# A change to a kernel

A Trainium2 kernel in raw Bass. Each change is traced through the code before it is run; then its result is given, and at the end why.

## The inputs

From the reference program:

~~~python
D_MODEL = 1024
BATCH = 1
SEQ = 2048
DEPTH = 2
GRID_W = 64
CTX_LEN = 256
N_EVEN = (DEPTH + 1) // 2
N_ODD = DEPTH // 2
EPS = 1e-6
GLA_HEADS = 4
GLA_DK = 64
GLA_DV = 128
GLA_GATE_RANK = 16
GLA_TAU = 16.0
GLA_CHUNK = 64
MLA_HEADS = 4
MLA_Q_RANK = 256
MLA_KV_RANK = 128
MLA_NOPE = 128
MLA_ROPE = 64
MLA_V = 128
ROPE_BASE = 10000.0
Q_BLOCK = 128
FOURIER_GROUPS = 4
FOURIER_GW = D_MODEL // FOURIER_GROUPS
D_FF = 2816
N_EXPERTS = 8
TOP_K = 2
D_FF_EXPERT = 3584
IN_SPLITS = (GLA_HEADS * GLA_DK, GLA_HEADS * GLA_DK, GLA_HEADS * GLA_DV, GLA_GATE_RANK, GLA_GATE_RANK,
             GLA_HEADS * GLA_DV, MLA_Q_RANK, MLA_KV_RANK, MLA_ROPE)
D_IN = (2 * GLA_HEADS * GLA_DK + 2 * GLA_HEADS * GLA_DV + 2 * GLA_GATE_RANK
        + MLA_Q_RANK + MLA_KV_RANK + MLA_ROPE)
MIX_WIDTH = GLA_HEADS * GLA_DV + MLA_HEADS * MLA_V
kernel_name = "hybrid_gla_mla_fnet_moe_dit"
~~~

The reference program's inputs, by name, type and shape:

~~~text
x: float32 [1, 2048, 1024]
c: float32 [1, 1024]
ctx: float32 [1, 256, 1024]
c_ctx: float32 [1024]
w_mod: float32 [2, 1024, 6144]
b_mod: float32 [2, 6144]
g_mix_pre: float32 [2, 1024]
g_mix_post: float32 [2, 1024]
g_ffn_pre: float32 [2, 1024]
g_ffn_post: float32 [2, 1024]
e_w_in: float32 [1, 1024, 2016]
e_w_gate_f: float32 [1, 16, 256]
e_b_gate_f: float32 [1, 256]
e_w_gate_b: float32 [1, 16, 256]
e_b_gate_b: float32 [1, 256]
e_gla_norm: float32 [1, 128]
e_q_norm: float32 [1, 256]
e_w_uq: float32 [1, 256, 768]
e_kv_norm: float32 [1, 128]
e_w_ukv: float32 [1, 128, 1024]
e_w_o: float32 [1, 1024, 1024]
e_w1: float32 [1, 1024, 2816]
e_w3: float32 [1, 1024, 2816]
e_w2: float32 [1, 2816, 1024]
o_w_o: float32 [1, 1024, 1024]
o_w_router: float32 [1, 1024, 8]
o_w1: float32 [1, 8, 1024, 3584]
o_w3: float32 [1, 8, 1024, 3584]
o_w2: float32 [1, 8, 3584, 1024]
~~~

## The kernel

This version passes the check below. Parts that the changes do not touch are left out, as marked.

~~~python
from contextlib import ExitStack
import numpy as np
import concourse.bass as bass
from concourse import mybir
F32 = mybir.dt.float32
U32 = mybir.dt.uint32
I32 = mybir.dt.int32
ALU = mybir.AluOpType
ACT = mybir.ActivationFunctionType
AXX = mybir.AxisListType.X
P = 128
BANK = 512
D = 1024
KD = D // P
SEQ = 2048
# ... lines 16 to 18 left out
NA = NT + NC
EPS = 1e-6
HEADS = 4
DK, DV = 64, 128
RANK = 16
QR, KVR, ROPE, NOPE = 256, 128, 64, 128
# ... lines 25 to 41 left out
    def sbuf(self, name, shape, dt=F32):
        return self.ctx.enter_context(self.nc.sbuf_tensor(f"{self.name}_{name}", shape, dt))
    def psum(self, name, shape, dt=F32):
        return self.ctx.enter_context(self.nc.psum_tensor(f"{self.name}_{name}", shape, dt))
    def sem(self, name):
        handle = self.ctx.enter_context(self.nc.semaphore(f"{self.name}_{name}"))
        self.numbers.append(handle.num)
        return handle
# ... lines 50 to 53 left out
def enter(nc, cc, w_mod, b_mod, g_mix_pre, g_ffn_pre, g_mix_post, g_ffn_post, src, w, dst, ident_d, cols_d, gate_d):
    NB = 4
    blocks = [(b * BANK, min(D_IN, (b + 1) * BANK)) for b in range(NB)]
    WIDE = 4 * BANK
# ... lines 58 to 64 left out
    with ExitStack() as ctx:
        m = Memory(nc, ctx, "en")
        W = m.sbuf("w", [P, KD, D_IN])
# ... lines 68 to 72 left out
        ACC = m.sbuf("acc", [P, 2, WIDE])
        onesP = m.sbuf("onesP", [P, 32])
        B = m.sbuf("b", [1, 2, WIDE])
# ... lines 76 to 102 left out
        ht_a, ht_v, banks_done, banks_a, banks_v = (m.sem(n) for n in ("ht_a", "ht_v", "banks_done", "banks_a", "banks_v"))
# ... lines 104 to 110 left out
        def _(sp):
            def chunk(c):
# ... lines 113 to 118 left out
                if k == 0:
                    if grp >= 2:
                        sp.wait_ge(row_done, grp - 1)
                    sp.dma_start(B[:, grp % 2], bm[l][:, q * WIDE:(q + 1) * WIDE]).then_inc(b_in[grp % 2], 16)
# ... lines 123 to 170 left out
        def _(pe):
# ... lines 172 to 210 left out
            def transposes(n):
                pe.wait_ge(xn_done, n + 1)
                if n:
                    pe.wait_ge(ht_a, n)
                    pe.wait_ge(ht_v, n)
# ... lines 216 to 218 left out
            def bank(n, b):
                a, z = blocks[b] if n >= NC else NEEDED[b]
                if n:
                    pe.wait_ge(banks_v if b % 2 else banks_a, 2 * (n - 1) + b // 2 + 1)
                for k in range(KD):
                    last = nc.tensor.matmul(psO[:, b, 0:z - a], HT[:, n % 2, k], W[:, k, a:z], start=k == 0, stop=k == KD - 1)
                last.then_inc(banks_done, 1)
# ... lines 226 to 229 left out
            for n in range(NA):
                pe.wait_ge(ht_a, n + 1)
                pe.wait_ge(ht_v, n + 1)
# ... lines 233 to 244 left out
        def _(act):
# ... lines 246 to 255 left out
            def front(n):
# ... lines 257 to 263 left out
                last.then_inc(ht_a, 1)
            def bank(n, b):
                a, z = blocks[b] if n >= NC else NEEDED[b]
                if n == 0 and b == 0:
                    act.wait_ge(o_cleared, 1)
                act.wait_ge(banks_done, NB * n + b + 1)
                if n >= 2 and b == 0:
                    act.wait_ge(o_stored[n % 2], 16 * (n // 2))
                nc.scalar.activation(O[:, n % 2, a:z], psO[:, b, 0:z - a], ACT.Copy).then_inc(banks_a, 1)
# ... lines 273 to 293 left out
        def _(dve):
# ... lines 295 to 333 left out
            def front(n):
# ... lines 335 to 341 left out
                last.then_inc(ht_v, 1)
            def weigh(c):
                grp, k = c // KD, c % KD
                dve.wait_ge(c_in[c % RING], 16 * (c // RING + 1))
                if k == 0:
                    dve.wait_ge(sil_done, 1)
                    dve.wait_ge(row_done, max(1, grp - 1))
                    last = nc.vector.tensor_scalar(ACC[:, grp % 2], CH[:, c % RING], SIL[:, k, 0:1], None, ALU.mult)
                else:
                    dve.wait_ge(chunk_added, c - KD)
                    last = nc.vector.scalar_tensor_tensor(ACC[:, grp % 2], CH[:, c % RING], SIL[:, k, 0:1], ACC[:, grp % 2], ALU.mult, ALU.add)
                last.then_inc(chunk_added, 1)
            def bank(n, b):
                a, z = blocks[b] if n >= NC else NEEDED[b]
                if n == 0 and b == 1:
                    dve.wait_ge(o_cleared, 1)
                dve.wait_ge(banks_done, NB * n + b + 1)
                if n >= 2 and b == 1:
                    dve.wait_ge(o_stored[n % 2], 16 * (n // 2))
                nc.vector.tensor_copy(O[:, n % 2, a:z], psO[:, b, 0:z - a]).then_inc(banks_v, 1)
# ... lines 362 to 377 left out
def dense(nc, mix_d, w_o, x0_d, gate0, cols, w1, w3, w2, gate1, x1_d, x2_d, ident_d, HX, clear):
    F = w1.shape[2]
    FW = 2 * P
    FC = F // FW
    NB = SEQ // BANK
    TB = BANK // P
    HB = BANK // 2
    HK = KD // 2
# ... lines 386 to 392 stand in the diff
    U2, U3, U4, C22, C12, C21 = range(1, 7)
    with ExitStack() as ctx:
        m = Memory(nc, ctx, "de")
        BIG = m.sbuf("big", [P, NT, D])
        TX = m.sbuf("tx", [P, 3, HK * HB])
        WR = m.sbuf("wr", [P, WRING, KD, FW])
# ... lines 399 to 404 stand in the diff
        eps = m.sbuf("eps", [P, 1])
        PS = m.psum("ps", [P, 8, BANK])
        YA = HX
        WO = BIG[:, 0:KD]
        MIX = [BIG[:, 8 + s] for s in range(2)]
# ... lines 410 to 418 stand in the diff
        XT = [HX[:, TB * p:TB * (p + 1)].rearrange("p t n -> p (t n)").rearrange("p (k n) -> p k n", k=KD) for p in range(NB)]
        n_clear = clear[0].shape[0] // P
# ... lines 421 to 428 left out
        sq_x0, root_x0, inv_x0, normed0, xt_done, ht_a, ht_v = (
            m.sem(n) for n in ("sq_x0", "root_x0", "inv_x0", "normed0", "xt_done", "ht_a", "ht_v"))
        w_in = [m.sem(f"w_in{s}") for s in range(WRING)]
# ... lines 432 to 437 stand in the diff
        sq_x, root_x, inv_x, normed = (m.sem(n) for n in ("sq_x", "root_x", "inv_x", "normed"))
        block = ctx.enter_context(nc.Block())
# ... lines 440 to 443 left out
        def rx(t):
            return BIG[:, 12 + t % RING] if t < NT - 1 else TX[:, 0]
        def settled_beside(n, lag):
            i = n % FC - 1 - lag
# ... lines 448 to 453 stand in the diff
        def _(sp):
            def load_mix(n):
# ... lines 456 to 466 left out
            def load_w(u):
                if u >= 2 * N:
                    return
                if u >= WRING:
                    sp.wait_ge(prod_done, PROD * (u - WRING + 1))
                sp.dma_start(WR[:, u % WRING], (w1v, w3v)[u % 2][u // 2 % FC]).then_inc(w_in[u % WRING], 16)
            def load_w2(n):
# ... lines 474 to 480 stand in the diff
                    sp.wait_ge(prod_done, PROD * 2 * N)
                elif t >= RING:
# ... lines 483 to 513 left out
            for n in range(N):
# ... lines 515 to 521 left out
                t = settled_beside(n, 1)
                if t is not None:
                    store_x2(t)
                t = settled_beside(n, 3)
                if t is not None and t + RING < NT - 1:
# ... lines 527 to 530 left out
            for t in range(NT - TB, NT):
# ... lines 532 to 535 left out
        def _(pe):
            pe.wait_ge(ident_in, 16)
            def turn_mix(n):
# ... lines 539 to 542 left out
                for k in range(KD):
                    last = nc.tensor.transpose(PS[:, k // 4, k % 4 * P:(k % 4 + 1) * P], MIX[n % 2][:, k * P:(k + 1) * P], ident[:, :])
                last.then_inc(mt_done, 1)
            def project_mix(n):
# ... lines 547 to 550 left out
                for h in range(2):
                    if n == 0:
                        pe.wait_ge(wo_in[h], 16)
                    for k in range(KD):
                        last = nc.tensor.matmul(PS[:, o_bank(n) + h], HM[n % 2][:, k], WO[:, k, h * BANK:(h + 1) * BANK],
                                                start=k == 0, stop=k == KD - 1)
                last.then_inc(o_done, 1)
            def turn_x(n):
# ... lines 559 to 561 left out
                elif n:
                    pe.wait_ge(ht_a, n)
                    pe.wait_ge(ht_v, n)
                for k in range(KD):
                    last = nc.tensor.transpose(PS[:, turn_bank(n) + k // 4, k % 4 * P:(k % 4 + 1) * P], XN[n % 2][:, k * P:(k + 1) * P], ident[:, :])
                last.then_inc(xt_done, 1)
            def up(u):
                n, w, s, p = u // 2, u % 2, u % WRING, u // 2 // FC
                def product(at, left, right, start=True):
                    for k in range(HK):
                        last = nc.tensor.matmul(PS[:, at, 0:HB], left[:, k], right[:, k], start=start and k == 0, stop=k == HK - 1, skip_group_check=not start)
                    last.then_inc(prod_done, 1)
                pe.wait_ge(w_in[s], 16 * (u // WRING + 1))
                if u % (2 * FC) == 0:
                    pe.wait_ge(ht_a, min(TB * (p + 1), NT))
                    pe.wait_ge(ht_v, min(TB * (p + 1), NT))
                if u:
                    pe.wait_ge(comb, COMB * (u - 1) + C22)
# ... lines 580 to 592 stand in the diff
                pe.wait_ge(q_done, u + 1)
                product(u % 2, quarter(s, 0, 1), tokens(p, 1, 0), start=False)
                if w:
# ... lines 596 to 623 stand in the diff
                    turn_mix(n + 1)
                project_mix(n)
                if n:
                    turn_x(n - 1)
            up(0)
            turn_x(NT - 1)
# ... lines 630 to 637 stand in the diff
            act.wait_ge(eps_set, 1)
            def take_mix(n):
                act.wait_ge(mt_done, n + 1)
                if n >= 2:
                    act.wait_ge(o_done, n - 1)
                nc.scalar.activation(HM[n % 2][:, 4:8], PS[:, 1].rearrange("p (k n) -> p k n", k=4), ACT.Copy).then_inc(hm_a, 1)
            def norm_o(n):
# ... lines 645 to 647 left out
                nc.scalar.activation(XN[n % 2].rearrange("p (h n) -> p h n", h=2), PS[:, o_bank(n):o_bank(n) + 2], ACT.Square,
# ... lines 649 to 656 left out
            def modulate(n):
                act.wait_ge(xt_done, n + 1)
                act.wait_ge(const_in, 32)
                for k in range(4, 8):
                    last = nc.scalar.activation(XT[n // TB][:, k, n % TB * P:(n % TB + 1) * P], PS[:, turn_bank(n) + 1, (k - 4) * P:(k - 3) * P],
                                                ACT.Identity, bias=mod[:, 0, k:k + 1], scale=mod[:, 1, k:k + 1])
                last.then_inc(ht_a, 1)
            def keep(u):
                n, w = u // 2, u % 2
                act.wait_ge(prod_done, PROD * u + P1)
                if w == 0 and n:
                    act.wait_ge(a_done, MULT * (n - 1) + 1)
                if w == 1 and n:
                    act.wait_ge(comb, COMB * (u - 2) + U2)
                nc.scalar.activation(TMP[:, w, 0], PS[:, u % 2, 0:HB], ACT.Copy).then_inc(q_done, 1)
            def silu(u):
                act.wait_ge(prod_done, PROD * u + P2)
                act.wait_ge(comb, COMB * u + U2)
                nc.scalar.activation(TMP[:, 0, 0], PS[:, u % 2, 0:HB], ACT.Silu).then_inc(s_done, 1)
                for q, made in ((3, C22), (1, C12), (2, C21)):
# ... lines 677 to 683 stand in the diff
                nc.scalar.activation(junk, YA[:, t], ACT.Square, accum_out=stat[:, 1, 0, t:t + 1]).then_inc(sq_y, 1)
                act.wait_ge(sq_y, t + 1)
                nc.scalar.activation(stat[:, 1, 1, t:t + 1], stat[:, 1, 0, t:t + 1], ACT.Sqrt, bias=eps[:, 0:1], scale=1.0 / D).then_inc(root_y, 1)
            def norm_x(t):
                act.wait_ge(summed, t + 1)
                nc.scalar.activation(junk, rx(t), ACT.Square, accum_out=stat[:, 1, 3, t:t + 1]).then_inc(sq_x, 1)
                act.wait_ge(sq_x, t + 1)
                nc.scalar.activation(stat[:, 1, 4, t:t + 1], stat[:, 1, 3, t:t + 1], ACT.Sqrt, bias=eps[:, 0:1], scale=1.0 / D).then_inc(root_x, 1)
# ... lines 692 to 701 left out
            for n in range(N):
                if n:
                    keep(2 * n)
# ... lines 705 to 717 stand in the diff
                    norm_y(t + 1)
                norm_x(t)
        @block.vector
        def _(dve):
            nc.vector.memset(eps[:, :], EPS).then_inc(eps_set, 1)
            def take_mix(n):
# ... lines 724 to 726 left out
                nc.vector.tensor_copy(HM[n % 2][:, 0:4], PS[:, 0].rearrange("p (k n) -> p k n", k=4)).then_inc(hm_v, 1)
            def add_x0(n):
# ... lines 729 to 732 left out
                nc.vector.scalar_tensor_tensor(XN[n % 2].rearrange("p (h n) -> p h n", h=2), PS[:, o_bank(n):o_bank(n) + 2],
# ... lines 734 to 743 left out
            def modulate(n):
                dve.wait_ge(xt_done, n + 1)
                for k in range(4):
# ... lines 747 to 784 stand in the diff
                nc.vector.tensor_tensor(T[:, 3], PS[:, 1 - u % 2, 0:HB], T[:, 2], ALU.add).then_inc(comb, 1)
# ... lines 786 to 791 stand in the diff
                if w:
                    made(C12)
                    hidden(3, 0, 1, 1, T[:, 1])
                product(P4)
                nc.vector.tensor_tensor(T[:, 2], T[:, 2], PS[:, 3, 0:HB], ALU.subtract).then_inc(comb, 1)
# ... lines 797 to 814 stand in the diff
                dve.wait_ge(inv_y, t + 1)
                nc.vector.scalar_tensor_tensor(YA[:, t], YA[:, t], stat[:, 1, 2, t:t + 1], G[:, :], ALU.mult, ALU.mult).then_inc(scaled, 1)
                dve.wait_ge(scaled, t + 1)
                dve.wait_ge(x1_in[t % RING], 16 * (t // RING + 1))
                nc.vector.tensor_tensor(rx(t), rx(t), YA[:, t], ALU.add).then_inc(summed, 1)
            def norm_x(t):
                dve.wait_ge(root_x, t + 1)
                nc.vector.reciprocal(stat[:, 1, 5, t:t + 1], stat[:, 1, 4, t:t + 1]).then_inc(inv_x, 1)
                dve.wait_ge(inv_x, t + 1)
                nc.vector.tensor_scalar(YA[:, t], rx(t), stat[:, 1, 5, t:t + 1], None, ALU.mult).then_inc(normed, 1)
            take_mix(0)
            for n in range(NT):
                if n + 1 < NT:
                    take_mix(n + 1)
                add_x0(n)
# ... lines 830 to 844 stand in the diff
                if t is not None:
                    add_x(t)
# ... lines 847 to 854 stand in the diff
                if t + 1 < NT:
                    add_x(t + 1)
                norm_x(t)
            dve.wait_ge(normed, NT)
        @block.gpsimd
        def _(pool):
            pool.memset(ZERO[:, :], 0.0).then_inc(zero_set, 1)
            pool.wait_ge(zero_set, 1)
            def weight_sums(u):
                w, s = u % 2, u % WRING
                pool.wait_ge(w_in[s], 16 * (u // WRING + 1))
                if u >= 2:
                    pool.wait_ge(prod_done, PROD * (u - 1))
                else:
                    pool.wait_ge((mt_done, o_done)[u], NT)
                A11, A12, A21, A22 = (quarter(s, i, j) for i in range(2) for j in range(2))
                nc.gpsimd.tensor_tensor(SM[w][:, 0], A11, A21, ALU.subtract).then_inc(w_sums, 1)
                pool.wait_ge(w_sums, SUMS * u + S3)
                nc.gpsimd.tensor_tensor(A21, A21, A22, ALU.add).then_inc(w_sums, 1)
                pool.wait_ge(w_sums, SUMS * u + S1)
# ... lines 875 to 883 stand in the diff
def mla_prepare(nc, proj_d, q_norm, kv_norm, rope_tok, ident_d, ckvT, krT, ckv, cqT):
    W = D_IN - COL_CQ
    KV, KR = COL_CKV - COL_CQ, COL_KR - COL_CQ
    RING = 4
    with ExitStack() as ctx:
# ... lines 889 to 891 left out
        N = m.sbuf("n", [P, 2, QR])
# ... lines 893 to 948 left out
        def _(dve):
            nc.vector.memset(eps[:, :], EPS).then_inc(eps_set, 1)
            dve.wait_ge(const_in, 48)
            def normalise(n):
# ... lines 953 to 967 left out
                nc.vector.tensor_scalar(N[:, s], x[:, 0:QR], stat[:, n, 4:5], None, ALU.mult)
# ... lines 969 to 993 left out
def mla_attend(nc, w_uqT, w_uq_rope, w_ukT, w_ukv, rope_feat, ident_d, ckvT, krT, ckv, cqT, mix_d, w2_d, wt_d):
# ... lines 995 to 1005 left out
    HB = BANK // 2
    FC = w2_d.shape[1] // (2 * P)
    PIECES = NE * FC * 2
    PER_T = PIECES // NT
    with ExitStack() as ctx:
# ... lines 1011 to 1022 left out
        MX = m.sbuf("mx", [P, HEADS * DV])
# ... lines 1024 to 1026 left out
        BR = m.sbuf("br", [P, RING, 2, 2, HB])
# ... lines 1028 to 1057 left out
        def _(sp):
# ... lines 1059 to 1079 left out
            for t in range(NT):
# ... lines 1081 to 1086 left out
                sp.dma_start(rows(mix_d[:, HEADS * DV:2 * HEADS * DV], t), MX[:, :]).then_inc(m_out, 16)
# ... lines 1088 to 1091 left out
        def _(pool):
            for i in range(PIECES):
                s = i % RING
                B11, B12, B21, B22 = (BR[:, s, h, c] for h in range(2) for c in range(2))
# ... lines 1096 to 1098 left out
                nc.gpsimd.tensor_tensor(BT[:, s, 0], B12, B11, ALU.subtract).then_inc(bt_made, 1)
                nc.gpsimd.tensor_tensor(BT[:, s, 2], B22, B12, ALU.subtract).then_inc(bt_made, 1)
                pool.wait_ge(bt_made, 4 * i + 1)
                nc.gpsimd.tensor_tensor(BT[:, s, 1], B22, BT[:, s, 0], ALU.subtract).then_inc(bt_made, 1)
                pool.wait_ge(bt_made, 4 * i + 3)
                nc.gpsimd.tensor_tensor(BT[:, s, 3], BT[:, s, 1], B21, ALU.subtract).then_inc(bt_made, 1)
# ... lines 1105 to 1273 left out
def gla(nc, proj_d, w_gate, b_gate, cum_d, rest_d, mask_d, ident_d, g, mix_d):
    C = P // 2
    QK = HEADS * DK
    W = HEADS * DV
# ... lines 1278 to 1287 left out
    with ExitStack() as ctx:
# ... lines 1289 to 1303 left out
        S = m.sbuf("s", [P, 2 * NA, HEADS, DV])
# ... lines 1305 to 1330 left out
        rooted, inverted, gained, mixed, stored = (m.sem(n) for n in ("rooted", "inverted", "gained", "mixed", "stored"))
# ... lines 1332 to 1338 left out
        def _(sp):
# ... lines 1340 to 1362 left out
            for i, t in enumerate(backward):
                if i == 0:
                    sp.wait_ge(d_done, NA)
                if i >= NR:
                    sp.wait_ge(mixed, i - NR + 1)
                    sp.dma_start(rows(mix_d[:, 0:W], backward[i - NR] - NC), O[:, backward[i - NR] - NC]).then_inc(stored, 16)
                sp.dma_start(R[:, i % NR], rows(proj_d[:, COL_R:COL_CQ], t)).then_inc(r_in[i % NR], 16)
            for i in range(NT - NR, NT):
                sp.wait_ge(mixed, i + 1)
# ... lines 1372 to 1483 left out
        def _(act):
# ... lines 1485 to 1502 left out
            def take(t):
# ... lines 1504 to 1506 left out
                nc.scalar.activation(S[C:P, b:b + 2].rearrange("p c h v -> p c (h v)"), psS[C:P, :], ACT.Copy).then_inc(ds_out, 1)
# ... lines 1508 to 1534 left out
        def _(dve):
# ... lines 1536 to 1538 left out
            def gates(t):
# ... lines 1540 to 1548 left out
                nc.vector.scalar_tensor_tensor(LA[:, grp % 2, j], NEG[:, j], 2.0, psU[:, :], ALU.mult, ALU.subtract).then_inc(u_out, 1)
# ... lines 1550 to 1610 left out
            def add(i):
                ps, o = psS if i % 2 else psT, O[:, backward[i] - NC]
                dve.wait_ge(outer_done, i + 1)
                nc.vector.tensor_tensor(o, o, ps[:, 0], ALU.add).then_inc(summed, 1)
# ... lines 1615 to 1665 left out
def fourier(nc, HX, tw1_d, tw2_d, dft_d, alt_d, wa_d, wb_d, x_d, order_d, gate, cols_mix, cols, w_router, iota_d, tri_d, ones_d, rows_d, level_d, x_out, xs_d,
# ... lines 1667 to 1675 left out
    with ExitStack() as ctx:
# ... lines 1677 to 1707 left out
        TMP = m.sbuf("tmp", [P, 2, 2, NE])
# ... lines 1709 to 1722 left out
        H = [HX[:, 4 * j:4 * j + 4] for j in range(4)]
# ... lines 1724 to 1735 left out
        a_done, at_out, al_out = m.sem("a_done"), m.sem("at_out"), m.sem("al_out")
# ... lines 1737 to 1739 left out
        sq_x, root_x, inv_x, normed, tr_done, ht_a, ht_v = (m.sem(n) for n in ("sq_x", "root_x", "inv_x", "normed", "tr_done", "ht_a", "ht_v"))
# ... lines 1741 to 1809 left out
            def bank():
                n = count[0]
                count[0] += 1
                return n
# ... lines 1814 to 2240 left out
NE = 8
UNIT = 32
HALVES = (128, 144, 176, 224)
NS = len(HALVES)
LIST = 32
JOBS = LIST - 1
# ... lines 2247 to 2265 left out
def finish(nc, ys_d, POS, GK, x_d, order_d, gate, out):
    DEPTH = 6
    with ExitStack() as ctx:
# ... lines 2269 to 2280 left out
        first, mixed, squared, rooted, inverted, scaled, summed = (
# ... lines 2282 to 2325 left out
        def _(dve):
            nc.vector.memset(eps[:, :], EPS).then_inc(eps_set, 1)
            dve.wait_ge(const_in, 16)
            def mix(t):
                s = t % DEPTH
                dve.wait_ge(first, t + 1)
                nc.vector.scalar_tensor_tensor(Y[:, s, 1], Y[:, s, 1], GK[:, 1, t:t + 1], Y[:, s, 0], ALU.mult, ALU.add).then_inc(mixed, 1)
# ... lines 2333 to 2344 left out
def experts(nc, xs_d, cols, ident_d, w1, w3, w2, wt, CT, GG, GK, ys_d):
    F = w1.shape[2]
    FW = 2 * P
    FC = F // FW
    HK = KD // 2
    HM = max(HALVES)
    TILES = -(-2 * HM // P)
    LOW = 7
    YW = (2 * HM - 2 * P) * D // P
    TURNS = {FC - 4: tuple(range(TILES)), FC - 3: tuple(range(TILES, 2 * TILES))}
    with ExitStack() as ctx:
# ... lines 2356 to 2361 left out
        YA = m.sbuf("ya", [P, 2 * YW])
        YM = m.sbuf("ym", [P, LOW, BANK])
        YO = m.sbuf("yo", [P, 2, 2, BANK])
        SA = m.sbuf("sa", [P, 3, P])
        W1 = m.sbuf("w1", [P, 2, KD, FW])
        W3 = m.sbuf("w3", [P, 2, KD, FW])
        W2 = m.sbuf("w2", [P, 2, 2, D])
        WT = m.sbuf("wt", [P, 2, 4, BANK])
        SM = m.sbuf("sm", [P, 2, 3, HK, P])
        TMP = m.sbuf("tmp", [P, 2, 4, HM])
        A = m.sbuf("a", [P, 2, 2 * HM])
        PS = m.psum("ps", [P, 8, BANK])
        const_in, share, share_made = (m.sem(n) for n in ("const_in", "share", "share_made"))
        passed_sp, passed_pool, passed_act, passed_pe, passed_dve = (m.sem(n) for n in ("passed_sp", "passed_pool", "passed_act", "passed_pe", "passed_dve"))
        w1_in, w3_in, w2_in = ([m.sem(f"{n}{s}") for s in range(2)] for n in ("w1_in", "w3_in", "w2_in"))
        x_in, tr_done, half_a, half_v, t_made = (m.sem(n) for n in ("x_in", "tr_done", "half_a", "half_v", "t_made"))
# ... lines 2378 to 2383 left out
        y_done, y_added = ([m.sem(f"{n}{t}") for t in range(len(HALVES))] for n in ("y_done", "y_added"))
        stored, y_free = m.sem("stored"), m.sem("y_free")
        left, mixed, c_made = m.sem("left"), m.sem("mixed"), m.sem("c_made")
# ... lines 2387 to 2405 left out
        def quarter(W, s, i, j):
            return W[:, s, j * HK:(j + 1) * HK, i * P:(i + 1) * P]
        @block.sync
        def _(sp):
# ... lines 2410 to 2431 left out
            for t, h in enumerate(HALVES):
                n, ahead = sized(sp, t)
                per, job = counts(h)
                with sp.Fori(0, n) as i:
# ... lines 2436 to 2468 left out
                    y0 = sp.snap(((j & 1) * YW).with_bounds(min_val=0, max_val=YW))
                    wide = [p for p in outs(h) if p[0] == 1 and p[3] == 0]
                    tails = [p for p in outs(h) if p[0] > 1]
                    pieces = 2 + len(wide) + len(tails)
# ... lines 2473 to 2499 left out
        def _(pool):
            def weight_sums(u, s, w, pairs):
                W, ready = ((W1, w1_in), (W3, w3_in))[w]
                pool.wait_ge(ready[s], pairs * 16 + 16)
                pool.wait_ge(prod["p3"], u + 1)
                A11, A12, A21, A22 = (quarter(W, s, i, j) for i in range(2) for j in range(2))
                nc.gpsimd.tensor_tensor(SM[:, w, 0], A11, A21, ALU.subtract).then_inc(sums["s3"], 1)
                pool.wait_ge(sums["s3"], u + 1)
                nc.gpsimd.tensor_tensor(A21, A21, A22, ALU.add).then_inc(sums["s1"], 1)
                pool.wait_ge(sums["s1"], u + 1)
                nc.gpsimd.tensor_tensor(SM[:, w, 1], A21, A11, ALU.subtract).then_inc(sums["s2"], 1)
                pool.wait_ge(sums["s2"], u + 1)
                nc.gpsimd.tensor_tensor(SM[:, w, 2], A12, SM[:, w, 1], ALU.subtract).then_inc(sums["s4"], 1)
            def left_sums(i, j, f, t, h):
                per, job = counts(h)
                pool.wait_ge(a_second, j * FC + (f + 2))
                if not isinstance(f, int) or f:
                    pool.wait_ge(y_done[t], i * job + f * per)
                done = (j * (FC - 1) + f) * 4
                A11, A21, A12, A22 = (A[:, b, r * P:(r + 1) * P] for b in range(2) for r in range(2))
                nc.gpsimd.tensor_tensor(SA[:, 1], A11, A21, ALU.subtract).then_inc(left, 1)
                pool.wait_ge(left, done + 1)
                nc.gpsimd.tensor_tensor(A21, A21, A22, ALU.add).then_inc(left, 1)
                pool.wait_ge(left, done + 2)
                nc.gpsimd.tensor_tensor(SA[:, 0], A21, A11, ALU.subtract).then_inc(left, 1)
                pool.wait_ge(left, done + 3)
                nc.gpsimd.tensor_tensor(SA[:, 2], A12, SA[:, 0], ALU.subtract).then_inc(left, 1)
            def recombine(i, j, t, h):
                per, job = counts(h)
                M1, M2, M3, M4, M5, M6, M7 = (YM[:, q] for q in range(LOW))
# ... lines 2530 to 2564 left out
        def _(pe):
# ... lines 2566 to 2582 left out
            for t, h in enumerate(HALVES):
# ... lines 2584 to 2589 left out
                with pe.Fori(0, n) as i:
                    j = pe.snap((i + ahead).with_bounds(min_val=0, max_val=JOBS))
                    at = side(pe, j)
                    def tokens(a, b):
                        return [XT[:, bass.ds(at, 1), a * HK + k, b * h:(b + 1) * h].rearrange("p a n -> p (a n)") for k in range(HK)]
                    def token_sum(q):
                        return [TX[:, bass.ds(at, 1), q, k, 0:h].rearrange("p a n -> p (a n)") for k in range(HK)]
                    def up(g, s, w, hooks):
                        W, u = (W1, W3)[w], g * 2 + w
                        def product(name, bank, left, right, start=True):
                            for k in range(HK):
                                last = nc.tensor.matmul(PS[:, bank, 0:h], left[:, k], right[k], start=start and k == 0, stop=k == HK - 1,
                                                        skip_group_check=not start)
                            last.then_inc(prod[name], 1)
# ... lines 2604 to 2627 left out
                    def lower(f, s, pair):
                        plain = isinstance(f, int) and f == FC - 1
                        g = j * FC + f
                        B = [[W2[:, s, b, c * BANK:(c + 1) * BANK] for c in range(2)] for b in range(2)]
                        A11, S1, A12, A22 = (A[:, b, r * P:(r + 1) * P] for b in range(2) for r in range(2))
                        S2, S3, S4 = (SA[:, q] for q in range(3))
# ... lines 2634 to 2641 left out
                        def bank(o):
                            if o < 3:
                                pe.wait_ge(y_added[t], first + 1)
                            else:
                                pe.wait_ge(y_added[t], first + (o - 1))
                            return 4 + o % 3
# ... lines 2648 to 2756 left out
                def quarter(a, b, k):
                    cols_b = bass.ds(half, HM) if b else slice(0, HM)
                    return XT[:, pick, a * HK + k, cols_b].rearrange("p a n -> p (a n)")
                def out(q, k):
                    return TX[:, pick, q, k].rearrange("p a n -> p (a n)")
                def made(part):
                    k = part % HK
                    if step == 0 and part < HK:
                        last = nc.vector.tensor_tensor(out(0, k), quarter(0, 1, k), quarter(0, 0, k), ALU.subtract)
                        if k == HK - 1:
                            last.then_inc(a_part, 1)
                    elif step == 0:
                        nc.vector.tensor_tensor(out(2, k), quarter(1, 1, k), quarter(0, 1, k), ALU.subtract)
                    elif part < HK:
                        if k == 0:
                            dve.wait_ge(a_part, j * 2 + 1)
                        last = nc.vector.tensor_tensor(out(1, k), quarter(1, 1, k), out(0, k), ALU.subtract)
                        if k == HK - 1:
                            last.then_inc(a_part, 1)
                    else:
                        if k == 0:
                            dve.wait_ge(a_part, j * 2 + 2)
                        last = nc.vector.tensor_tensor(out(3, k), out(1, k), quarter(1, 0, k), ALU.subtract)
                        if k == HK - 1:
                            last.then_inc(t_made, 1)
# ... lines 2782 to 2806 left out
                        def product(name):
                            dve.wait_ge(prod[name], u + (3 if name == "p3" else 1))
# ... lines 2809 to 2886 left out
def build(nc, a, out):
# ... lines 2888 to 2892 left out
    mix = scratch("mix", [SEQ, D])
# ... lines 2894 to 2897 left out
    wt = nc.dram_tensor("wt", [NE, a["o_w2"].shape[1] // (2 * P), P, 4, BANK], F32).ap()
# ... lines 2899 to 2909 left out
    with ExitStack() as ctx:
# ... lines 2911 to 2914 left out
        with ExitStack() as inner:
            HX = Memory(nc, inner, "hx").sbuf("h", [P, NT, D])
# ... lines 2917 to 2946 left out
    S = np.concatenate([-sin[:, :q], sin[:, :q], -sin[:, q:], sin[:, q:]], 1).astype(f)
# ... lines 2948 to 2951 left out
    for d, upto, after in (("f", j <= i, j > i), ("b", j >= i, j < i)):
# ... lines 2953 to 3018 left out
~~~

## The check

Each version is built for the chip and then run in the instruction-level simulator with its race detector on. The run must end, and the outputs must be finite and agree with the reference within bounds. A version can fail by a data race, a semaphore race, a deadlock, NaN or inf, wrong values, a read of memory that it has not written, or a refusal by the build. The simulator fills memory that was never written with NaN and refuses most reads of bytes that still belong to an earlier tile. The race detector takes semaphore waits and drains, with what follows from them, as order. Queue order serves between TensorE's matmuls and transposes, except in the row-tile case below; on another engine it does not order a compute instruction's write after an earlier compute instruction's read, whatever the distance. It also counts as data races, when nothing orders them, two engines on one PSUM bank and 32-partition quadrant, reads included; two matmuls from different row tiles of one tiling mode into one bank and quadrant; and two Pool instructions in which different Q7 cores both read or both write the same 16 partitions, the cores being counted from each operand's start partition. A wait on an engine's compute instruction covers its earlier compute instructions. Most reads of SBUF or PSUM bytes last written under another tensor's name are refused, padding included.

## Change 1, to the kernel above

~~~diff
--- before.py
+++ after.py
@@ -386,7 +386,10 @@
     N = FC * NB
     RING = 3
     WRING = 3
-    PER = TB * 2
+    PAIRS = TB // 2
+    LOW = 7
+    PER = PAIRS * LOW
+    LSUMS, RSUMS = 4, 4
     PROD, SUMS, COMB, MULT = 7, 4, 6, 4
     P1, P6, P7, P2, P5, P3, P4 = range(1, 8)
     S3, S1, S2, S4 = range(1, 5)
@@ -399,6 +402,8 @@
         W2 = m.sbuf("w2", [P, 2, 2, D])
         G = m.sbuf("g", [P, D])
         ZERO = m.sbuf("zero", [P, D])
+        MX = m.sbuf("mx", [P, PER - 2 * TB, BANK])
+        SA = m.sbuf("sa", [P, 3, PAIRS, P])
         ident = m.sbuf("ident", [P, P])
         mod = m.sbuf("mod", [P, 2, KD])
         stat = m.sbuf("stat", [P, 2, 6, NT])
@@ -410,9 +415,11 @@
         HM = [BIG[:, 10 + s].rearrange("p (k n) -> p k n", k=KD) for s in range(2)]
         X0 = [BIG[:, 12 + s] for s in range(2)]
         XN = [BIG[:, 14 + s] for s in range(2)]
-        ACC = BIG[:, 0:TB]
+        ACC = [BIG[:, q // 2, q % 2 * BANK:(q % 2 + 1) * BANK] for q in range(2 * TB)] + [MX[:, q] for q in range(PER - 2 * TB)]
+        WT = [BIG[:, 5, BANK:D], BIG[:, 9, BANK:D], BIG[:, 7, 0:BANK]]
         SM = [BIG[:, at:at + 2].rearrange("p a n -> p (a n)")[:, 0:3 * HK * P].rearrange("p (s k n) -> p s k n", s=3, k=HK) for at in (8, 4)]
-        A = BIG[:, 6:8].rearrange("p b (h n) -> p b h n", h=2)
+        A = BIG[:, 6].rearrange("p (h n) -> p h n", h=2)
+        AV = A.rearrange("p h (r t n) -> p h t r n", t=2, n=P)
         TMP = BIG[:, 10:12].rearrange("p w (q n) -> p w q n", q=4)
         junk = BIG[:, 15]
         TXv = [TX[:, s].rearrange("p (k n) -> p k n", k=HK) for s in range(3)]
@@ -432,6 +439,7 @@
         w2_in = [m.sem(f"w2_in{s}") for s in range(2)]
         w_sums, t_made, prod_done, q_done, comb = (m.sem(n) for n in ("w_sums", "t_made", "prod_done", "q_done", "comb"))
         s_done, a_done, y_done, y_added = (m.sem(n) for n in ("s_done", "a_done", "y_done", "y_added"))
+        a_sums, w2_sums, y_mixed, y_whole = (m.sem(n) for n in ("a_sums", "w2_sums", "y_mixed", "y_whole"))
         x1_in = [m.sem(f"x1_in{s}") for s in range(RING)]
         x2_stored = [m.sem(f"x2_stored{s}") for s in range(RING)]
         sq_y, root_y, inv_y, scaled, summed = (m.sem(n) for n in ("sq_y", "root_y", "inv_y", "scaled", "summed"))
@@ -448,6 +456,26 @@
             return (n // FC - 1) * TB + i if n >= FC and 0 <= i < TB else None
         def quarter(s, i, j):
             return WR[:, s, j * HK:(j + 1) * HK, i * P:(i + 1) * P]
+        def plain(n):
+            return n % FC == FC - 1
+        def whole(n):
+            return n // FC * ((FC - 1) * PER + 2 * TB) + n % FC * PER
+        def nth_sums(n):
+            return n - n // FC
+        def mix(eng, ops, p, r):
+            M1, M2, M3, M4, M5, M6, M7 = (ACC[r * LOW + q] for q in range(LOW))
+            y0, y1 = (YA[:, p * TB + 2 * r + t] for t in range(2))
+            mixed, pieces = (p * PAIRS + r) * 3, (p * PAIRS + r) * 4
+            ops.tensor_tensor(M6, M1, M6, ALU.add).then_inc(y_mixed, 1)
+            ops.tensor_tensor(y0[:, 0:BANK], M1, M2, ALU.add).then_inc(y_whole, 1)
+            eng.wait_ge(y_mixed, mixed + 1)
+            ops.tensor_tensor(M7, M6, M7, ALU.add).then_inc(y_mixed, 1)
+            eng.wait_ge(y_whole, pieces + 1)
+            ops.tensor_tensor(M1, M6, M5, ALU.add).then_inc(y_mixed, 1)
+            eng.wait_ge(y_mixed, mixed + 3)
+            ops.tensor_tensor(y0[:, BANK:D], M1, M3, ALU.add).then_inc(y_whole, 1)
+            ops.tensor_tensor(y1[:, 0:BANK], M7, M4, ALU.subtract).then_inc(y_whole, 1)
+            ops.tensor_tensor(y1[:, BANK:D], M7, M5, ALU.add).then_inc(y_whole, 1)
         def tokens(p, i, j):
             return XT[p][:, i * HK:(i + 1) * HK, j * HB:(j + 1) * HB]
         @block.sync
@@ -474,7 +502,7 @@
                 if n >= N:
                     return
                 if n >= 2:
-                    sp.wait_ge(y_done, PER * (n - 1))
+                    sp.wait_ge(y_done, whole(n - 1))
                 sp.dma_start(W2[:, n % 2], w2v[n % FC]).then_inc(w2_in[n % 2], 16)
             def load_x1(t):
                 if t == NT - 1:
@@ -580,13 +608,13 @@
                 product(u % 2, quarter(s, 0, 0), tokens(p, 0, 0))
                 pe.wait_ge(w_sums, SUMS * u + S2)
                 if u % (2 * FC) == 0:
-                    pe.wait_ge(t_made, 4 * (p + 1))
+                    pe.wait_ge(t_made, 4 * p + 3)
                 if u:
                     pe.wait_ge(comb, COMB * (u - 1) + C12)
                 else:
                     pe.wait_ge(ht_a, NT - 1)
                     pe.wait_ge(ht_v, NT - 1)
-                product(2, SM[w][:, 1], TXv[1])
+                product(2, SM[w][:, 1], TXv[1 - p % 2])
                 if u:
                     pe.wait_ge(comb, COMB * (u - 1) + C21)
                 product(3, SM[w][:, 0], tokens(p, 0, 1))
@@ -596,28 +624,42 @@
                     pe.wait_ge(s_done, MULT * n + 1)
                 elif u:
                     pe.wait_ge(a_done, MULT * (n - 1) + 1)
-                product(1 - u % 2, quarter(s, 1, 0), TXv[0])
+                product(1 - u % 2, quarter(s, 1, 0), TXv[p % 2])
                 pe.wait_ge(comb, COMB * u + U2)
                 pe.wait_ge(w_sums, SUMS * u + S4)
                 product(2, SM[w][:, 2], tokens(p, 1, 1))
                 pe.wait_ge(comb, COMB * u + U3)
+                if u % (2 * FC) == 0:
+                    pe.wait_ge(t_made, 4 * (p + 1))
                 product(3, quarter(s, 1, 1), TXv[2])
             def down(n):
-                pe.wait_ge(a_done, MULT * (n + 1))
-                pe.wait_ge(w2_in[n % 2], 16 * (n // 2 + 1))
-                for j in range(PER):
-                    i = n * PER + j
+                B = [[W2[:, n % 2, f, h * BANK:(h + 1) * BANK] for h in range(2)] for f in range(2)]
+                def bank(i):
                     if i >= 4:
                         pe.wait_ge(y_added, i - 3)
                     else:
                         pe.wait_ge(scaled0, NT)
                         pe.wait_ge(ht_a, NT)
                         pe.wait_ge(ht_v, NT)
-                    t, h = j // 2, j % 2
-                    for f in range(2):
-                        last = nc.tensor.matmul(PS[:, 4 + i % 4], A[:, n % 2, f, t * P:(t + 1) * P], W2[:, n % 2, f, h * BANK:(h + 1) * BANK],
-                                                start=f == 0, stop=f == 1)
-                    last.then_inc(y_done, 1)
+                    return PS[:, 4 + i % 4]
+                pe.wait_ge(w2_in[n % 2], 16 * (n // 2 + 1))
+                if plain(n):
+                    pe.wait_ge(a_done, MULT * (n + 1))
+                    for j in range(2 * TB):
+                        t, h = j // 2, j % 2
+                        out = bank(whole(n) + j)
+                        for f in range(2):
+                            last = nc.tensor.matmul(out, A[:, f, t * P:(t + 1) * P], B[f][h], start=f == 0, stop=f == 1)
+                        last.then_inc(y_done, 1)
+                    return
+                pe.wait_ge(a_sums, LSUMS * (nth_sums(n) + 1))
+                pe.wait_ge(w2_sums, RSUMS * (nth_sums(n) + 1))
+                for r in range(PAIRS):
+                    A11, A12, S1, A22 = AV[:, 0, 0, r], AV[:, 1, 0, r], AV[:, 0, 1, r], AV[:, 1, 1, r]
+                    S2, S3, S4 = (SA[:, q, r] for q in range(3))
+                    for q, (left, right) in enumerate(((A11, B[0][0]), (A12, B[1][0]), (S4, B[1][1]), (A22, WT[2]), (S1, WT[0]), (S2, WT[1]), (S3, B[0][1]))):
+                        out = bank(whole(n) + r * LOW + q)
+                        nc.tensor.matmul(out, left, right, start=True, stop=True).then_inc(y_done, 1)
             turn_mix(0)
             for n in range(NT):
                 if n + 1 < NT:
@@ -630,8 +672,8 @@
             up(1)
             for n in range(1, N):
                 up(2 * n)
+                down(n - 1)
                 up(2 * n + 1)
-                down(n - 1)
             down(N - 1)
         @block.scalar
         def _(act):
@@ -677,7 +719,7 @@
                     act.wait_ge(comb, COMB * u + made)
                     nc.scalar.activation(TMP[:, 0, q], TMP[:, 0, q], ACT.Silu).then_inc(s_done, 1)
             def norm_y(t):
-                act.wait_ge(y_added, ((t // TB + 1) * FC - 1) * PER + (t % TB + 1) * 2)
+                act.wait_ge(y_added, whole((t // TB + 1) * FC) - 2 * TB + 2 * (t % TB) + 2)
                 if t:
                     act.wait_ge(sq_y, t)
                     act.wait_ge(sq_x, max(0, t - 1))
@@ -705,13 +747,13 @@
                 silu(2 * n)
                 if n == 0:
                     modulate(NT - 1)
+                t = settled_beside(n, 2)
+                if t is not None:
+                    norm_x(t)
                 keep(2 * n + 1)
                 t = settled_beside(n, 0)
                 if t is not None:
                     norm_y(t)
-                t = settled_beside(n, 1)
-                if t is not None:
-                    norm_x(t)
             norm_y(NT - TB)
             for t in range(NT - TB, NT):
                 if t + 1 < NT:
@@ -747,38 +789,45 @@
                     last = nc.vector.tensor_scalar(XT[n // TB][:, k, n % TB * P:(n % TB + 1) * P], PS[:, turn_bank(n), k * P:(k + 1) * P],
                                                    mod[:, 1, k:k + 1], mod[:, 0, k:k + 1], ALU.mult, ALU.add)
                 last.then_inc(ht_v, 1)
-            def token_sums(p):
-                dve.wait_ge(ht_a, TB * (p + 1))
-                dve.wait_ge(ht_v, TB * (p + 1))
-                if p:
-                    dve.wait_ge(prod_done, PROD * 2 * FC * p)
-                nc.vector.tensor_tensor(TXv[0], tokens(p, 0, 1), tokens(p, 0, 0), ALU.subtract).then_inc(t_made, 1)
-                dve.wait_ge(t_made, 4 * p + 1)
-                nc.vector.tensor_tensor(TXv[1], tokens(p, 1, 1), TXv[0], ALU.subtract).then_inc(t_made, 1)
-                nc.vector.tensor_tensor(tokens(p, 0, 1), tokens(p, 1, 1), tokens(p, 0, 1), ALU.subtract).then_inc(t_made, 1)
-                dve.wait_ge(t_made, 4 * p + 3)
-                nc.vector.tensor_tensor(TXv[2], TXv[1], tokens(p, 1, 0), ALU.subtract).then_inc(t_made, 1)
+            def token_sum(p, q):
+                if q == 0:
+                    dve.wait_ge(ht_a, TB * (p + 1))
+                    dve.wait_ge(ht_v, TB * (p + 1))
+                last_u = 2 * FC * p - 1
+                if p and q != 1:
+                    dve.wait_ge(prod_done, PROD * last_u + (P6, 0, P5, P4)[q])
+                if q:
+                    dve.wait_ge(t_made, 4 * p + q)
+                T1, T2, T3 = TXv[p % 2], TXv[1 - p % 2], tokens(p, 0, 1)
+                out, left, right = ((T1, tokens(p, 0, 1), tokens(p, 0, 0)), (T3, tokens(p, 1, 1), tokens(p, 0, 1)),
+                                    (T2, tokens(p, 1, 1), T1), (TXv[2], T2, tokens(p, 1, 0)))[q]
+                nc.vector.tensor_tensor(out, left, right, ALU.subtract).then_inc(t_made, 1)
             def combine(u):
                 n, w = u // 2, u % 2
-                T, S, H = TMP[:, w], TMP[:, 0], A[:, n % 2]
+                T, S = TMP[:, w], TMP[:, 0]
+                following = (u + 1) // (2 * FC) if (u + 1) % (2 * FC) == 0 and u + 1 < 2 * N else None
                 def made(k):
                     dve.wait_ge(comb, COMB * u + k)
                 def product(k):
                     dve.wait_ge(prod_done, PROD * u + k)
                 def hidden(k, i, j, q, right):
                     dve.wait_ge(s_done, MULT * n + k)
-                    nc.vector.tensor_tensor(H[:, i, j * HB:(j + 1) * HB], S[:, q], right, ALU.mult).then_inc(a_done, 1)
+                    nc.vector.tensor_tensor(A[:, i, j * HB:(j + 1) * HB], S[:, q], right, ALU.mult).then_inc(a_done, 1)
                 product(P6)
                 dve.wait_ge(q_done, u + 1)
                 nc.vector.tensor_tensor(T[:, 1], PS[:, 2, 0:HB], T[:, 0], ALU.add).then_inc(comb, 1)
                 product(P7)
                 made(U2)
                 nc.vector.tensor_tensor(T[:, 2], PS[:, 3, 0:HB], T[:, 1], ALU.add).then_inc(comb, 1)
+                if following:
+                    token_sum(following, 0)
                 if w:
                     product(P2)
-                    if n >= 2:
-                        dve.wait_ge(y_done, PER * (n - 1))
+                    if n:
+                        dve.wait_ge(y_done, whole(n))
                     hidden(1, 0, 0, 0, PS[:, u % 2, 0:HB])
+                if following:
+                    token_sum(following, 1)
                 product(P5)
                 made(U3)
                 nc.vector.tensor_tensor(T[:, 1], PS[:, 1 - u % 2, 0:HB], T[:, 1], ALU.add).then_inc(comb, 1)
@@ -786,6 +835,8 @@
                 if w:
                     made(C22)
                     hidden(2, 1, 1, 3, T[:, 3])
+                if following:
+                    token_sum(following, 2)
                 product(P3)
                 made(C22)
                 nc.vector.tensor_tensor(T[:, 1], PS[:, 2, 0:HB], T[:, 1], ALU.add).then_inc(comb, 1)
@@ -797,18 +848,25 @@
                 if w:
                     made(C21)
                     hidden(4, 1, 0, 2, T[:, 2])
+                if following:
+                    token_sum(following, 3)
             def add(n):
-                c = n % FC
-                for j in range(PER):
-                    i = n * PER + j
-                    t, h = j // 2, j % 2
-                    acc = ACC[:, t, h * BANK:(h + 1) * BANK]
+                c, p = n % FC, n // FC
+                for j in range(2 * TB if plain(n) else PER):
+                    i = whole(n) + j
                     dve.wait_ge(y_done, i + 1)
+                    if plain(n):
+                        out = YA[:, p * TB + j // 2, j % 2 * BANK:(j % 2 + 1) * BANK]
+                        if j % 4 == 0:
+                            dve.wait_ge(y_whole, 4 * (p * PAIRS + j // 4 + 1))
+                    else:
+                        out = ACC[j]
                     if c == 0:
-                        nc.vector.tensor_copy(acc, PS[:, 4 + i % 4]).then_inc(y_added, 1)
+                        if p and j == 0:
+                            dve.wait_ge(y_whole, 4 * PAIRS * p)
+                        nc.vector.tensor_copy(out, PS[:, 4 + i % 4]).then_inc(y_added, 1)
                     else:
-                        out = YA[:, n // FC * TB + t, h * BANK:(h + 1) * BANK] if c == FC - 1 else acc
-                        nc.vector.tensor_tensor(out, PS[:, 4 + i % 4], acc, ALU.add).then_inc(y_added, 1)
+                        nc.vector.tensor_tensor(out, PS[:, 4 + i % 4], out, ALU.add).then_inc(y_added, 1)
             def add_x(t):
                 dve.wait_ge(root_y, t + 1)
                 nc.vector.reciprocal(stat[:, 1, 2, t:t + 1], stat[:, 1, 1, t:t + 1]).then_inc(inv_y, 1)
@@ -830,15 +888,16 @@
                 if n:
                     modulate(n - 1)
                 if n == TB:
-                    token_sums(0)
+                    for q in range(4):
+                        token_sum(0, q)
                 norm_x0(n)
             for n in range(N):
                 combine(2 * n)
                 if n == 0:
                     modulate(NT - 1)
+                else:
+                    add(n - 1)
                 combine(2 * n + 1)
-                if (n + 1) % FC == 0 and n + 1 < N:
-                    token_sums((n + 1) // FC)
                 if n == FC:
                     dve.wait_ge(g1_in, 16)
                 t = settled_beside(n, 1)
@@ -847,8 +906,6 @@
                 t = settled_beside(n, 2)
                 if t is not None:
                     norm_x(t)
-                if n:
-                    add(n - 1)
             add(N - 1)
             add_x(NT - TB)
             for t in range(NT - TB, NT):
@@ -875,9 +932,45 @@
                 nc.gpsimd.tensor_tensor(SM[w][:, 1], A21, A11, ALU.subtract).then_inc(w_sums, 1)
                 pool.wait_ge(w_sums, SUMS * u + S2)
                 nc.gpsimd.tensor_tensor(SM[w][:, 2], A12, SM[w][:, 1], ALU.subtract).then_inc(w_sums, 1)
-            for u in range(2 * N):
-                weight_sums(u)
-                for t in range(2 * u, min(2 * u + 2, n_clear)):
+            def right_sums(n):
+                pool.wait_ge(w2_in[n % 2], 16 * (n // 2 + 1))
+                if n:
+                    pool.wait_ge(y_done, whole(n))
+                B11, B12, B21, B22 = (W2[:, n % 2, f, h * BANK:(h + 1) * BANK] for f in range(2) for h in range(2))
+                nc.gpsimd.tensor_tensor(WT[0], B12, B11, ALU.subtract).then_inc(w2_sums, 1)
+                pool.wait_ge(w2_sums, RSUMS * nth_sums(n) + 1)
+                nc.gpsimd.tensor_tensor(B12, B22, B12, ALU.subtract).then_inc(w2_sums, 1)
+                nc.gpsimd.tensor_tensor(WT[1], B22, WT[0], ALU.subtract).then_inc(w2_sums, 1)
+                pool.wait_ge(w2_sums, RSUMS * nth_sums(n) + 3)
+                nc.gpsimd.tensor_tensor(WT[2], WT[1], B21, ALU.subtract).then_inc(w2_sums, 1)
+            def left_sums(n):
+                def made(k):
+                    pool.wait_ge(a_sums, LSUMS * nth_sums(n) + k)
+                pool.wait_ge(a_done, MULT * (n + 1))
+                if n:
+                    pool.wait_ge(y_done, whole(n))
+                nc.gpsimd.tensor_tensor(SA[:, 1], AV[:, 0, 0], AV[:, 0, 1], ALU.subtract).then_inc(a_sums, 1)
+                made(1)
+                nc.gpsimd.tensor_tensor(AV[:, 0, 1], AV[:, 0, 1], AV[:, 1, 1], ALU.add).then_inc(a_sums, 1)
+                made(2)
+                nc.gpsimd.tensor_tensor(SA[:, 0], AV[:, 0, 1], AV[:, 0, 0], ALU.subtract).then_inc(a_sums, 1)
+                made(3)
+                nc.gpsimd.tensor_tensor(SA[:, 2], AV[:, 1, 0], SA[:, 0], ALU.subtract).then_inc(a_sums, 1)
+            weight_sums(0)
+            weight_sums(1)
+            for n in range(N):
+                if n + 1 < N:
+                    weight_sums(2 * n + 2)
+                if plain(n):
+                    for r in range(PAIRS):
+                        pool.wait_ge(y_added, whole(n) - PER + (r + 1) * LOW)
+                        mix(pool, nc.gpsimd, n // FC, r)
+                else:
+                    right_sums(n)
+                    left_sums(n)
+                if n + 1 < N:
+                    weight_sums(2 * n + 3)
+                for t in range(4 * n, min(4 * n + 4, n_clear)):
                     for c in clear:
                         pool.dma_start(rows(c, t), ZERO[:, :]).then_inc(cleared, 16)
             pool.wait_ge(cleared, 16 * n_clear * len(clear))
~~~

### Trace

1. The hunks, in order.
 - Constants: PAIRS=2, LOW=7, PER=14 (was 8), LSUMS=RSUMS=4.
 - Buffers: new `MX` [P,6,512] and `SA` [P,3,2,128].
 - Views: `ACC` becomes 14 pieces in BIG 0..3 and MX. `WT` lies in upper BIG 5, upper BIG 9 and lower BIG 7. `A` is single, in BIG 6, with view `AV`.
 - Semaphores: a_sums, w2_sums, y_mixed, y_whole.
 - Helpers: `plain`, `whole`, `nth_sums`, and `mix`, which writes YA from ACC.
 - SP: the W2 reload waits on `whole(n - 1)`.
 - PE `up`: the T1 and T2 slots swap with p, and the t_made waits are split. PE `down`: seven products per pair, or the plain form on the last chunk. The order becomes up(2n), down(n-1), up(2n+1).
 - ACT: norm_y count and norm_x position.
 - DVE: `token_sum` interleaved in `combine`; `add` moved between the two combines.
 - Pool: `right_sums`, `left_sums`, `mix`.

2. Sizes. F=2816 gives FC=11; NB=4, N=44, TB=4. whole(n) = n//11*148 + n%11*14, so whole(9)=126, whole(10)=140, whole(11)=148.
 SBUF bytes per partition: BIG 65536, HX 65536, TX 12288, WR 24576, W2 16384, G 4096, ZERO 4096, MX 12288, SA 3072, ident 512, stat 768, mod 64, eps 4. The sum is 209220, against about 208 KiB. It fits as far as the printed allocations show; lines 2911 to 2914 are left out.

3. Do the BIG views overlap? SM at 8 covers BIG 8 and BIG 9 0:512; SM at 4 covers BIG 4 and BIG 5 0:512. TMP is 10 and 11, rx is 12 to 14, junk is 15. ACC 0..3, A 6 and WT are disjoint from these. WT's first write comes after `weight_sums(1)`, which waited `o_done` NT, and `weight_sums(0)`, which waited `mt_done` NT, so WO and MIX are finished. This closes.

4. Algebra. `SA[:,1]` = A11-A21 = S3, A21 becomes S1 = A21+A22, `SA[:,0]` = S1-A11 = S2, `SA[:,2]` = A12-S2 = S4. WT[0] = B12-B11, B12 becomes B22-B12, WT[1] = B22-WT[0], WT[2] = WT[1]-B21. The products M1..M7 are A11·B11, A12·B21, S4·B22, A22·T4, S1·T1, S2·T2, S3·T3. `mix` forms M1+M2, M1+M6+M5+M3, M1+M6+M7-M4 and M1+M6+M7+M5, which is the Winograd form. `AV[:, h, t, r]` is the token tile 2r+t. The values agree, and matmul operands are in SBUF with outputs in PSUM.

5. token_sum, p=1, run inside combine(21). T1 goes to TXv[1], which held block 0's T2, last read by unit 21's P6; `PROD * last_u + P6` covers it. The new T2 goes to TXv[0], the old T1, read by P5, covered. TXv[2] waits P4. PE waits t_made 4p+3 before P6, and 4p+4 before P4. This closes.

6. Is there a cycle? For n=9: Pool does weight_sums(20), right_sums(9), left_sums(9), weight_sums(21). PE does up(20), down(9), up(21). up(20) needs only weight_sums(20), which needs prod_done 7*19. down(9) needs left_sums(9), hence a_done 40 from combine(19), already past. PE's banks need y_added from `add(9)`, which DVE issues after combine(20), fed by up(20). combine(21) waits y_done whole(10)=140, which down(9) gives before up(21). No cycle appears in the printed waits.

7. A and W2 reuse. `hidden` waits y_done whole(n) before overwriting A. left_sums(n) waits a_done 4(n+1). The W2 reload waits whole(n-1), and PE issued those products only after w2_sums reached its count, so Pool's reads are finished too. ACC's next copy waits `y_whole` 8p at j==0. This closes.

8. `mix` writes YA, and `YA = HX`. But `XT = [HX[:, TB * p:TB * (p + 1)]...]` is the same memory: XT[p] is tiles 4p..4p+3 flattened as (k 8, n 512). So YA tile 4p, columns 0:512, is XT[p] with k=0, every token. Is XT[p] dead when Pool writes it?
 Block 0: the plain chunk is n=10, whose units 20 and 21 both read XT[0]. Pool at n=10 runs `weight_sums(22)`, then `pool.wait_ge(y_added, whole(n) - PER + (r + 1) * LOW)` = 140-14+7 = 133 for r=0, then `mix(pool, nc.gpsimd, 0, 0)`, whose second instruction writes `y0[:, 0:BANK]`.
 y_added 133 is the seventh piece of add(9). DVE runs it in `combine(2 * n); add(n - 1); combine(2 * n + 1)` at n=10, before combine(21).
 PE issues up(20), down(9), up(21). So y_added can reach 133, and later 140, with up(21) unfinished; for r=0 down(9) itself may still be running.

9. Does some other wait cover up(21)? `weight_sums(22)` waits `PROD * (u - 1)` = 147, which is units 0..20; unit 21 brings 148..154. Its w_in wait concerns load_w(22), which waits 7*20 = 140. `weight_sums(23)`, which would wait 154, comes after the mix. Within mix the waits are on y_mixed and y_whole, Pool's own counts. Nothing before the write reaches past 147.

10. Is up(21) then ordered after the write? Its waits are w_in, comb, q_done, ht, s_done and w_sums of unit 21, the last given by weight_sums(21) in Pool's iteration 9, before mix. `y_whole` is awaited by DVE only, in `add`. There is no order in either direction.

11. The conflicting reads: up(21)'s `product(u % 2, quarter(s, 0, 0), tokens(p, 0, 0))` reads XT[0] k 0..3, columns 0:256, and k=0 is exactly `y0[:, 0:BANK]`. P7, P2 and P3 also read XT[0] while the remaining mix pieces, with r=1 at y_added 140, fill tiles 2 and 3 (k 4..7). The architecture page of the Trainium skill says engines run in parallel and synchronise only through semaphores. The earlier code wrote YA only in `add` at c == FC-1, after combine(2n+1) had seen the block's last products; that order went with the removed lines.

12. Remaining places. The plain add of chunk 10 runs after combine(22) and waits y_whole, so it is late enough. norm_y's count is whole(11)-8+2(t%4)+2, which is 142 for t=0: the two plain pieces of that tile. In mix on Pool all operands start at partition 0, so each Q7 core keeps its own partitions; the in-place M1 write waits the y_whole piece that read it.

13. Weighing. The unordered Pool write into HX against PE's reads of XT[p] by unit 2n+1 of the plain chunk occurs in every block, first at n=10, and no printed wait removes it on any schedule. Wrong values may follow from it, but the race detector meets the pair itself. The SBUF total has room and no earlier fault was found. The forecast is a data race on HX.

Verdict before the run: it fails with a data race (chance of passing: 4 in 100).

### Result

The version failed with a data race.

~~~text
RaceCondition: Single-core race (core 0)
READ(hx_h) without proper synchronization with prior op WRITE(hx_h) which is Pool instruction #1252, but this READ is only synchronized with Pool instructions through #1234.
Prior Instruction I-25263 :  PL TensorTensor out=[dt.float32@hx_h_set:[[16384, 128], [1, 512]]] in=[dt.float32@de_big_set:[[16384, 128], [1, 512]], dt.float32@de_big_set+512:[[16384, 128], [1, 512]]] op=AluOpType.add  update:S[de_y_whole]++1
Current Instruction I-16479 :  PE Matmult wait:S[de_comb]>=124 out=[dt.float32@de_ps_set+512:[[4096, 128], [1, 256]]] in=[dt.float32@hx_h_set:[[16384, 128], [1, 256]], dt.float32@de_wr_set:[[6144, 128], [1, 128]]] start_tensor_calc=True stop_tensor_calc=False tile_size=(128, 128) tile_position=(0, 0) 
~~~

## Trying a fix

Step 8 found it, with steps 9 to 11. Pool's WRITE #1252 is `mix`'s M1+M2 into `y0[:, 0:BANK]`; the PE READ waiting `de_comb` 124 (6·20+C22) is unit 21's first product. The repair orders all of the block's products before `mix`.

~~~diff
--- before.py
+++ after.py
@@ -963,4 +963,5 @@
                     weight_sums(2 * n + 2)
                 if plain(n):
+                    pool.wait_ge(prod_done, PROD * (2 * n + 2))
                     for r in range(PAIRS):
                         pool.wait_ge(y_added, whole(n) - PER + (r + 1) * LOW)
~~~

At n=10 the wait is 154, the last product of unit 21, so every read of XT[0] precedes both pairs' writes; the other three blocks follow alike. The risk is a cycle, but unit 21 needs only `weight_sums(21)`, issued in Pool's iteration 9, and `add(9)` needs no mix. DVE first needs `y_whole` in `add(10)`, after `combine(21)`. No space is added. A second hidden fault in the large change remains the main doubt. Chance of passing: 88 in 100.

The patched version passed the check.

The run confirms the cure: no race and no deadlock with Pool waiting for 154 before the first `mix`; it was not run on a chip. What is given up is the overlap of `mix` with unit 21. The forecast's "unit 21 needs only `weight_sums(21)`" is too short: `up(21)` also waits for `w_in`, `comb`, `q_done` and `s_done`, and it stands in PE's queue behind `down(9)`, which needs `right_sums(9)` and `left_sums(9)`. Pool issues all three of these sums before the new wait, so they close no cycle. The printed code shows no other place to mend.

## Why change 1 failed

A write into memory that has a second view must be ordered after the last read, through that view, of the bytes it replaces. `YA = HX` makes this so here. Before the change, the DVE's own product waits in `combine(2n+1)` stood in front of `add`, which made the first write of a block's results into `YA`.

A chip would be exposed too: the skill's architecture page says engines run in parallel and unsynchronised access is a real hazard. Tokens could be overwritten, depending on timing (not run).

The trace in hindsight. The forecast was right. Step 8 decided it through the `YA`/`XT` alias, and steps 9 to 11 proved it; the message names step 11's exact pair.

Step 6 is false in "up(20) needs only weight_sums(20)": it also waits for `w_in`, `q_done` and `comb`, the first count of the last being 6*19+4=118.

Step 7 is false for a plain chunk in "PE issued those products only after w2_sums reached its count": `down` returns there before that wait. Pool does not read W2 for such a chunk, so the conclusion stands.

Step 10 is false in listing "ht" among the waits of up(21): those stand under `if u % (2 * FC) == 0` or in the u=0 branch. It is also false in "`y_whole` is awaited by DVE only": Pool waits for it inside `mix`, as step 9 says. PE does not wait for it, so the step's conclusion stands.

Step 11 is false in "wrote YA only in `add`": `add_x` and `norm_x` write `YA[:, t]` too, though only for settled tiles.

Step 2's total of 209220 bytes recounts correctly but leaves open the allocations in lines left out. The passing run of the patched version settles that the space suffices and shows that, with step 6's order of work kept and one wait added, the check finds no cycle and no second fault.

To carry over. When work that writes a result buffer moves to another engine or to an earlier point, look for other views of that buffer, here `YA` and `XT` on `HX`. Check that the writer is ordered, by its own wait or through other waits, after the last read of the same bytes through each view, and count the semaphore to the exact unit.
